# A change to a kernel

A Trainium2 kernel in raw Bass. Each change is traced through the code before it is run; then its result is given, and at the end why.

## The inputs

From the reference program:

~~~python
D_MODEL = 1024
BATCH = 1
SEQ = 512
DEPTH = 1
GRID_W = 64
MEM_LEN = 256
HEAD_DIM = 64
NA_HEADS = 8
NA_WIDTH = NA_HEADS * HEAD_DIM
CONV_WIDTH = D_MODEL - NA_WIDTH
MIX_WIDTH = NA_WIDTH + CONV_WIDTH
CONV_K = 3
NA_WIN_ROWS = 8
NA_WIN_COLS = 16
MEM_HEADS = 4
MEM_HEAD_DIM = 128
MEM_WIDTH = MEM_HEADS * MEM_HEAD_DIM
N_EXPERTS = 16
EC_CAPACITY_FACTOR = 2
EXPERT_FF = 2048
LN_EPS = 1e-5
DN_ALPHA = (2 * DEPTH) ** 0.25
DN_BETA = (8 * DEPTH) ** -0.25
kernel_name = "hybrid_na2d_shortconv_memxattn_ecmoe"
_drawn_inputs = setup_inputs
def setup_inputs(seed: int = 0) -> dict:
    key = jax.random.key(seed)
    ks = jax.random.split(key, 20)
    nrm = lambda k, shape, scale: jax.random.normal(k, shape, jnp.float32) * scale
    L = DEPTH
    return {
        "x": nrm(ks[0], (BATCH, SEQ, D_MODEL), 1.0),
        "mem": nrm(ks[1], (BATCH, MEM_LEN, D_MODEL), 1.0),
        "w_in": nrm(ks[2], (L, D_MODEL, 3 * NA_WIDTH + 3 * CONV_WIDTH), D_MODEL ** -0.5),
        "na_rpb": nrm(ks[3], (L, NA_HEADS, 2 * NA_WIN_ROWS - 1, 2 * NA_WIN_COLS - 1), 0.1),
        "conv_w": nrm(ks[4], (L, CONV_K, CONV_WIDTH), CONV_K ** -0.5),
        "w_mix_out": nrm(ks[5], (L, MIX_WIDTH, D_MODEL), MIX_WIDTH ** -0.5 * DN_BETA),
        "ln1_g": 1.0 + nrm(ks[6], (L, D_MODEL), 0.02),
        "ln1_b": nrm(ks[7], (L, D_MODEL), 0.02),
        "w_mem_q": nrm(ks[8], (L, D_MODEL, MEM_WIDTH), D_MODEL ** -0.5),
        "w_mem_k": nrm(ks[9], (L, D_MODEL, MEM_WIDTH), D_MODEL ** -0.5),
        "w_mem_v": nrm(ks[10], (L, D_MODEL, MEM_WIDTH), D_MODEL ** -0.5),
        "w_mem_out": nrm(ks[11], (L, MEM_WIDTH, D_MODEL), MEM_WIDTH ** -0.5 * DN_BETA),
        "ln2_g": 1.0 + nrm(ks[12], (L, D_MODEL), 0.02),
        "ln2_b": nrm(ks[13], (L, D_MODEL), 0.02),
        "w_router": nrm(ks[14], (L, D_MODEL, N_EXPERTS), D_MODEL ** -0.5),
        "w_exp_gate": nrm(ks[15], (L, N_EXPERTS, D_MODEL, EXPERT_FF), D_MODEL ** -0.5),
        "w_exp_up": nrm(ks[16], (L, N_EXPERTS, D_MODEL, EXPERT_FF), D_MODEL ** -0.5),
        "w_exp_down": nrm(ks[17], (L, N_EXPERTS, EXPERT_FF, D_MODEL), EXPERT_FF ** -0.5 * DN_BETA),
        "ln3_g": 1.0 + nrm(ks[18], (L, D_MODEL), 0.02),
        "ln3_b": nrm(ks[19], (L, D_MODEL), 0.02),
    }
def setup_inputs(seed=0):
    import zlib
    import numpy as np
    out = dict(_drawn_inputs(seed))
    spreads = {}
    factors = {'na_rpb': 8.0,
     'ln1_b': 2.804,
     'ln3_g': 24.741,
     'ln3_b': 24.153,
     'ln2_g': 2.678,
     'ln2_b': 3.719}
    for name, (base, spread) in spreads.items():
        noise = np.random.default_rng([zlib.crc32(name.encode()), seed]).standard_normal(out[name].shape)
        drawn = base * np.exp(spread * noise) if base else spread * noise
        out[name] = __import__('jax').numpy.asarray(drawn.astype(out[name].dtype))
    for name, factor in factors.items():
        out[name] = (out[name] * factor).astype(out[name].dtype)
    return out
~~~

## The kernel

This version passes the check below. Parts that the changes do not touch are left out, as marked.

~~~python
from contextlib import ExitStack
import concourse.bass as bass
import numpy as np
from concourse import mybir
F32 = mybir.dt.float32
F32R = mybir.dt.float32r
ALU = mybir.AluOpType
ACT = mybir.ActivationFunctionType
AX = mybir.AxisListType.X
P = 128
D, S, M = 1024, 512, 256
KT, TT, MT = D // P, S // P, M // P
GRID_W, ROWS = 64, S // 64
# ... lines 14 to 16 left out
E, CAP, FF = 16, 64, 2048
PAIRS = E // 2
ALPHA = float(2 ** 0.25)
EPS = 1e-5
FMIN = float(np.finfo(np.float32).min)
SLOT = 4096
# ... lines 23 to 32 left out
    return "xT" if j in IN_XT else FIRST_SLOT[j]
USED_FIRST = {j: max(m for m in range(j) if m not in (EARLY, SCATTERED) and place(m) == place(j))
              for j in range(FIRST_LOTS, CPP)}
def landings(j):
# ... lines 37 to 43 stand in the diff
C_SWAP = C_BELOW + 128
C_SEL = C_SWAP + 2 * E
C_ALL = C_SEL + 4 * E
def shape_constants():
    c = np.zeros((P, C_ALL), np.float32)
    i = np.arange(P)
    row, at = i % ROWS, i % ROWS * GRID_W + i // ROWS
    c[:, C_ID:C_ID + P] = i[:, None] == i[None, :]
    c[:, C_TRI:C_TRI + P] = at[:, None] <= at[None, :]
    c[:, C_UPTO:C_UPTO + P] = row[:, None] <= row[None, :]
    c[:, C_BELOW:C_BELOW + P] = row[:, None] < row[None, :]
    c[:, C_SWAP:C_SWAP + 2 * E] = i[:, None] == (np.arange(2 * E)[None, :] + E) % (2 * E)
# ... lines 56 to 63 stand in the diff
KIND = (0, 1, 1, 2)
PJ_MK, PJ_MV, PJ_C, PJ_H, PJ_B, PJ_OUT, PJ_MQ = 8, 12, 14, 18, 22, 26, 34
PJ_X1_LOGITS, PJ_ROUTER_T, PJ_ROUTER, PJ_MO = 42, 43, 44, 45
TN_NA, TN_X1, TN_MP, TN_AFF, TN_MASK = 0, 16, 24, 32, 33
# ... lines 68 to 72 left out
EP = 32
PIECES = 32
PIECE_CHUNK = [c for c in range(8) for _ in range(4)]
V_PIECES, MK_PIECES, MV_PIECES, CONV_PIECES = range(8, 12), range(12, 16), range(16, 20), range(20, 32)
PIECE_PJ = list(range(8)) + [None for _ in V_PIECES] + list(range(PJ_MK, PJ_MV)) + [None for _ in MV_PIECES] \
    + list(range(PJ_C, PJ_OUT))
# ... lines 79 to 90 left out
def build(nc, x, x_turned, mem_turned, dense, na_bias, conv_w, ln1_g, ln1_b,
          ln2_g, ln2_b, router, experts, ln3_g, ln3_b, consts, out):
    with ExitStack() as ctx:
        def sb(name, *shape):
            return ctx.enter_context(nc.sbuf_tensor(name, [P, *shape], F32))
        def sem(name):
            return ctx.enter_context(nc.semaphore(name))
        ring = sb("ring", SLOTS * SLOT)
        res = sb("res", TT, D)
        xT = sb("xT", KT, S)
        yt = sb("yt", SLOT)
        work = sb("work", 6 * 512)
        kv = sb("kv", 2048)
        ln = sb("ln", 2, D)
        cst = sb("cst", C_N)
# ... lines 106 to 109 left out
        def parts(name, tensor, at, *shape):
            return nc.alloc_sbuf_tensor_at(name, [P, *shape], F32R, offset=nc.lookup_mloc(tensor).addr + 4 * at)
# ... lines 112 to 140 left out
        ident = cst[:, C_ID:C_ID + P]
        y_acc = xT[:, :, :].rearrange("p k t -> p (k t)").rearrange("p (t d) -> p t d", t=TT)
        xeT = yt[:, 0:1024].rearrange("p (k n) -> p k n", k=KT)
        hidT = yt[:, 1024:1536].rearrange("p (s n) -> p s n", s=4)
        ye = yt[:, 1536:2560]
        scat = yt[:, 2560:3072].rearrange("p (t n) -> p t n", t=TT)
        pick = yt[:, 3072:3584].rearrange("p (t e n) -> p t e n", t=TT, e=2)
        pick_g = yt[:, 3584:4096].rearrange("p (t e n) -> p t e n", t=TT, e=2)
        last_hidT = [hidT, work[:, 0:512].rearrange("p (s n) -> p s n", s=4)]
        last_y = ye[:, 0:512]
        last_rows, last_g, last_b = work[:, 2048:2560], work[:, 2560:3072], kv[:, 512:1024]
        half_sum = kv[:, 1024:1152]
        of_token = cst[:, C_HALF_ROW:C_HALF_ROW + 2 * TT].rearrange("p (t n) -> p t n", t=TT)
        ln3_rows = [work[0:1, 2048:3072], kv[0:1, 1024:2048]]
        silu = [work[:, 512 * b:512 * b + 512] for b in range(2)]
        hid = [work[:, 1024 + 512 * b:1536 + 512 * b] for b in range(2)]
        rank = kv[:, 0:64].rearrange("p (i t e) -> p i t e", i=PAIRS, t=TT)
        gate = kv[:, 64:128].rearrange("p (i t e) -> p i t e", i=PAIRS, t=TT)
        aff = kv[:, 128:192].rearrange("p (t e) -> p t e", t=TT)
# ... lines 160 to 179 stand in the diff
        nmax = [stat[:, 2 * b:2 * b + 2] for b in range(2)]
        ssum = [stat[:, 4 + 2 * b:6 + 2 * b] for b in range(2)]
        rsum = [stat[:, 8 + 2 * b:10 + 2 * b] for b in range(2)]
        bn = stat[:, 12:24].rearrange("p (a n) -> p a n", a=2)
        var_eps = stat[:, 26:27]
        def rstd(t):
            return stat[:, 44 + t:45 + t]
# ... lines 187 to 194 left out
        pj, ps, pt, pv = bank[0:2], bank[2:4], bank[4:6], bank[6:8]
# ... lines 196 to 203 left out
        ln_in = sem("ln_in")
# ... lines 205 to 217 left out
        gate_kept, gathered, xe_kept = sem("gate_kept"), sem("gathered"), sem("xe_kept")
# ... lines 219 to 221 left out
        turned = sem("turned")
        turn_kept = [sem(f"turn_kept{b}") for b in range(2)]
# ... lines 224 to 229 left out
        var_ready, gained, rstd_ready, normed = (sem(n) for n in ("var_ready", "gained", "rstd_ready", "normed"))
        vec = sem("vec")
        logits_done, lmaxed, lexped, aff_ready, chosen_ready, ranked = (
            sem(n) for n in ("logits_done", "lmaxed", "lexped", "aff_ready", "chosen_ready", "ranked"))
# ... lines 234 to 243 stand in the diff
        scat_turned, scat_kept, last_ye, last_mixed, last_kept = (
            sem(n) for n in ("scat_turned", "scat_kept", "last_ye", "last_mixed", "last_kept"))
        slots_found, slots_kept, ln_spread, ln_halved, rows_laid = (
# ... lines 247 to 314 left out
        def _(sp):
# ... lines 316 to 320 left out
            def load_rooms(j, rooms, landed):
                for row, cols, room in rooms:
                    sp.dma_start(room, exp_src(0, j)[:, row, cols]).then_inc(landed, 16)
# ... lines 324 to 356 left out
            for c, done in ((6, 15), (7, 19), (CH_OUT, 23), (CH_OUT + 1, 27)):
                sp.wait_ge(lo_split, done)
                load_pre(c)
            sp.wait_ge(maxed, NU - 1)
            sp.dma_start(res[:], x.rearrange("(t p) d -> p t d", p=P)).then_inc(res_in, 16)
# ... lines 362 to 377 left out
            sp.dma_start(late, consts[:, C_N:C_ALL]).then_inc(late_in, 16)
# ... lines 379 to 386 left out
            sp.wait_ge(turned, TN_MASK + 1)
            sp.wait_ge(above_ready, 1)
            load_rooms(EARLY, early_in_choice, early_in)
            sp.wait_ge(normed, 2 * TT)
# ... lines 391 to 400 left out
            for row, to in zip((ln3_g, ln3_b), ln3_rows):
                sp.dma_start(to, row).then_inc(ln_in, 16)
# ... lines 403 to 415 left out
            for t in range(TT):
                sp.wait_ge(normed, 2 * TT + t + 1)
# ... lines 418 to 421 left out
        def _(pool):
            nc.gpsimd.memset(neg_half, -0.5).then_inc(half_set, 1)
            for a in range(2):
                k = slice(4 * a, 4 * a + 4)
                pool.wait_ge(first_hi, a + 1)
                nc.gpsimd.tensor_tensor(piece[:, 0, 1, k, :], raw_piece(0)[:, k, :], piece[:, 0, 0, k, :].bitcast(F32),
                                        ALU.subtract).then_inc(first_lo, 1)
            def out_low(g):
# ... lines 430 to 433 left out
                nc.gpsimd.tensor_tensor(lo, raw, hi.bitcast(F32), ALU.subtract).then_inc(out_lo_pool, 1)
            for p in range(1, PIECES):
                pool.wait_ge(hi_split, p)
                nc.gpsimd.tensor_tensor(piece[:, p % 2, 1, :, :], raw_piece(p), piece[:, p % 2, 0, :, :].bitcast(F32),
                                        ALU.subtract).then_inc(lo_split, 1)
# ... lines 439 to 441 left out
            def inverse_std(n):
                pool.wait_ge(var_ready, n + 1)
                nc.gpsimd.tensor_tensor(rstd(n % TT), var_eps, neg_half, ALU.pow).then_inc(rstd_ready, 1)
            for g in POOL_GROUPS[len(POOL_EARLY):]:
                out_low(g)
            for n in range(2 * TT):
                inverse_std(n)
                for g in range(2 * n, min(2 * n + 2, MQ_GROUPS)):
                    k = slice(2 * g, 2 * g + 2)
                    pool.wait_ge(mq_hi_split, g + 1)
                    nc.gpsimd.tensor_tensor(mq_w[1][:, k, :], pre_chunk(CH_MQ)[:, k, :], mq_w[0][:, k, :].bitcast(F32),
                                            ALU.subtract).then_inc(mq_lo_split, 1)
                if n == TT - 1:
                    for h in range(MO_GROUPS):
# ... lines 456 to 461 stand in the diff
                                        ALU.mult).then_inc(y_started, 1)
            pool.wait_ge(ln_in, 32 * 3)
            for a in range(2):
                nc.gpsimd.partition_broadcast(ln[:, a, :], ln3_rows[a]).then_inc(ln_spread, 1)
# ... lines 466 to 482 left out
        def _(act):
            def load_ln(g, b):
                act.dma_start(ln[:, 0, :], g.to_broadcast([P, D])).then_inc(ln_in, 16)
                act.dma_start(ln[:, 1, :], b.to_broadcast([P, D])).then_inc(ln_in, 16)
# ... lines 487 to 491 left out
            def split(p):
# ... lines 493 to 498 left out
                nc.scalar.activation(piece[:, p % 2, 0, :, :], raw_piece(p), ACT.Copy).then_inc(hi_split, 1)
            def keep_turn(n, dst):
                act.wait_ge(turned, n + 1)
                nc.scalar.activation(dst, pt[n % 2][:, :].rearrange("p (a b) -> p a b", a=4), ACT.Copy)\
                    .then_inc(turn_kept[n % 2], 1)
            def keep_proj(n, dst, width=512):
                act.wait_ge(projected, n + 1)
                nc.scalar.activation(dst, pj[n % 2][:, 0:width], ACT.Copy).then_inc(proj_kept[n % 2], 1)
            def split_x(k):
                act.wait_ge(x_in[k // 2], 16)
                nc.scalar.activation(x_hi[:, k, :], x_raw[:, k, :], ACT.Copy).then_inc(x_hi_kept, 1)
            def split_first(a):
                k = slice(4 * a, 4 * a + 4)
                act.wait_ge(first_in, 16)
                nc.scalar.activation(piece[:, 0, 0, k, :], raw_piece(0)[:, k, :], ACT.Copy).then_inc(first_hi, 1)
# ... lines 514 to 521 left out
            nc.scalar.activation(edge_x[0].rearrange("p k (s t) -> p k s t", s=2), edge_tokens(x_raw), ACT.Copy)                .then_inc(edge_hi_kept, 1)
# ... lines 523 to 535 left out
            for a in range(2):
                k = slice(4 * a, 4 * a + 4)
                nc.scalar.activation(m_hi[:, k, :], memT[:, k, :], ACT.Copy).then_inc(mem_hi_split, 1)
# ... lines 539 to 541 left out
            for a in range(2):
                nc.scalar.activation(vp[:, a, :], px[a][:, :], ACT.Copy).then_inc(v_kept_act, 1)
            def keep_att(hp):
                act.wait_ge(pv_done, 4 * hp + 4)
                nc.scalar.activation(y_hi[:, hp, :], pv[hp % 2][:, :], ACT.Copy).then_inc(att_hi, 1)
            def split_out(g):
                raw, hi, _ = out_group(g)
                nc.scalar.activation(hi, raw, ACT.Copy).then_inc(out_hi, 1)
            for u in range(NU):
                act.wait_ge(maxed, u + 1)
                if u >= 2:
                    act.wait_ge(turned, TN_NA + u - 1)
# ... lines 554 to 566 left out
                for n in FILL[u]:
# ... lines 568 to 574 left out
                    elif n >= PJ_B:
                        act.wait_ge(conv_gated, n - PJ_B + 1)
                        nc.scalar.activation(y_hi[:, 4 + n - PJ_B, :], pj[n % 2][:, :], ACT.Copy).then_inc(conv_hi, 1)
# ... lines 578 to 601 left out
            for g in range(MQ_GROUPS):
                k = slice(2 * g, 2 * g + 2)
                nc.scalar.activation(mq_w[0][:, k, :], pre_chunk(CH_MQ)[:, k, :], ACT.Copy).then_inc(mq_hi_split, 1)
            def keep_x1(t):
                for a in range(2):
                    n = TN_X1 + 2 * t + a
                    act.wait_ge(turned, n + 1)
                    nc.scalar.activation(x_hi[:, 4 * a:4 * a + 4, P * t:P * t + P],
                                         pt[n % 2][:, :].rearrange("p (a b) -> p a b", a=4), ACT.Copy).then_inc(x1_hi, 1)
            def mem_exp(v):
                b = v % 2
                act.wait_ge(maxed, NU + v + 1)
                act.wait_ge(turned, TN_MP + v - 1 if v >= 2 else TN_NA + NU)
# ... lines 615 to 632 left out
            for h in range(MH):
                keep_proj(PJ_MQ + 4 + h, cq[:, h, 256:512], 256)
                nc.scalar.activation(mo_w[0][:, h, :], pre_chunk(CH_MO)[:, h, :], ACT.Copy).then_inc(mo_hi_split, 1)
            keep_proj(PJ_X1_LOGITS, x1_logits)
            keep_proj(PJ_ROUTER_T, router_t)
            act.wait_ge(normed, TT)
            load_ln(ln2_g, ln2_b)
            for v in range(MU):
                if v >= 2:
                    act.wait_ge(pv_done, NU + v - 1)
                keep_turn(TN_MP + v, prT[v % 2])
                if v + 2 < MU:
                    mem_exp(v + 2)
# ... lines 646 to 653 stand in the diff
                act.wait_ge(exp_used, i * CPP + (CPE * e + 4 * g + 3))
                nc.scalar.activation(silu[g], bank[2 * g][:, :], ACT.Silu).then_inc(silu_done, 1)
            def keep_hidden(i, e, g, to):
                act.wait_ge(hid_turned, i * 4 + (2 * e + g + 1))
                nc.scalar.activation(to, bank[4][:, :].rearrange("p (s n) -> p s n", s=4), ACT.Copy).then_inc(hidT_kept, 1)
            def experts(i, last=False):
                for e in range(1 if last else 2):
# ... lines 661 to 665 left out
                    if last:
                        nc.scalar.activation(last_y, bank[5][:, :], ACT.Copy).then_inc(last_ye, 1)
                        act.wait_ge(ln_spread, 2)
                        for a, to in enumerate((last_g, last_b)):
                            for n in range(2):
                                h = slice(64 * n, 64 * n + 64)
                                nc.scalar.activation(to[h, :], ln[h, a, 512 * n:512 * n + 512], ACT.Copy).then_inc(ln_halved, 1)
                        continue
                    for n in range(2):
                        nc.scalar.activation(ye[64 * e:64 * e + 64, 512 * n:512 * n + 512],
                                             bank[5][64 * n:64 * n + 64, :], ACT.Copy).then_inc(ye_kept, 1)
# ... lines 677 to 683 left out
        def _(pe):
            def turn(n, blocks):
                if n >= 2:
                    pe.wait_ge(turn_kept[n % 2], n // 2)
                for a, (src, rows, cols) in enumerate(blocks):
                    mm = nc.tensor.transpose(pt[n % 2][0:cols, a * P:a * P + rows], src, ident[0:rows, 0:rows])
                mm.then_inc(turned, 1)
# ... lines 691 to 704 left out
            def keep_clock(n):
                for _ in range(n):
                    nc.tensor.matmul(pv[0][:, 0:128], ident, cst[:, 0:128], start=True, stop=True)
            def turns_kept(n):
                for b in range(2):
                    pe.wait_ge(turn_kept[b], n // 2 + 1)
            def v_from_x(p):
                hi, lo = (piece[:, p % 2, h].rearrange("p k n -> p (k n)").rearrange("p (k n) -> p k n", k=2)
                          for h in range(2))
                k0 = 2 * (p - V_PIECES[0])
# ... lines 715 to 772 left out
            def mem_v(p):
                hi, lo = (piece[:, p % 2, h].rearrange("p k n -> p (k n)").rearrange("p (k n) -> p k n", k=2)
                          for h in range(2))
                k0 = 2 * (p - MV_PIECES[0])
# ... lines 777 to 796 left out
            def na_scores(u):
# ... lines 798 to 803 left out
                for j in range(2):
                    h = slice(64 * j, 64 * j + 64)
                    at = M * (u % 2)
# ... lines 807 to 868 left out
            def turn_res(first, t, done):
                pe.wait_ge(normed, done)
# ... lines 871 to 910 left out
            def mem_pv(v):
                t, hp = divmod(v, 2)
                n = TN_MP + v
                pe.wait_ge(turn_kept[n % 2], n // 2 + 1)
# ... lines 915 to 942 left out
            def router_through_x1():
                n = PJ_X1_LOGITS
                pe.wait_ge(proj_kept[n % 2], n // 2)
                pe.wait_ge(router_scaled, 1)
# ... lines 947 to 951 left out
                router_products(n, lambda k: pre_chunk(CH_MO_T)[:, k, :], True, True).then_inc(projected, 1)
            def router_turned():
                n = PJ_ROUTER
# ... lines 955 to 961 stand in the diff
            turn_res(TN_X1, 3, 4)
            mem_scores(0)
            mem_scores(1)
# ... lines 965 to 981 left out
            for part, o in enumerate((o_hi, o_lo)):
                for h in range(MH):
                    mm = nc.tensor.matmul(ps[1][EP * h:EP * h + EP, :], wo_router[:, h, :], o[:, h, :].bitcast(F32),
# ... lines 985 to 996 stand in the diff
            pe.wait_ge(aff_ready, 1)
            turn(TN_AFF, [(aff[:, 2 * b:2 * b + 2, :].rearrange("p t e -> p (t e)"), P, 2 * E) for b in range(2)])
# ... lines 999 to 1029 stand in the diff
                elif first and j == EARLY:
                    pe.wait_ge(early_in, 16 * len(early))
                elif first and j == SCATTERED:
                    pe.wait_ge(scattered_in, 16 * len(scattered))
                elif first and j in IN_XT:
                    pe.wait_ge(xT_in, 16 * (IN_XT.index(j) + 2))
                elif first:
# ... lines 1037 to 1041 left out
            def turn_scat():
                pe.wait_ge(picked, PAIRS + 1)
# ... lines 1044 to 1095 left out
            def scatter_before(i, cs):
                for c in cs:
# ... lines 1098 to 1100 left out
                    else:
                        pe.wait_ge(mix_kept, i * MIX + (c - MIX))
                    mm = nc.tensor.matmul(pv[(c + 1) % 2][:, :], scat[:, t, :], ye[:, 512 * n:512 * n + 512],
                                          start=True, stop=True)
# ... lines 1105 to 1114 stand in the diff
                        if not first:
                            pe.wait_ge(mix_kept, i * MIX)
                        for t in range(TT):
                            mm = nc.tensor.transpose(pv[0][:, P * t:P * t + P], pick_g[:, t].rearrange("p e n -> p (e n)"),
                                                     ident)
                        mm.then_inc(mixed, 1)
                    for g in range(2):
                        if not first or e:
                            pe.wait_ge(hid_ready, i * 4 + (2 * e + g - 1))
# ... lines 1124 to 1134 stand in the diff
                                pe.wait_ge(xe_kept, i * 2 + 2)
# ... lines 1136 to 1141 stand in the diff
                                                          exp_rhs(j, first, k, c), start=kk == 0, stop=kk == KT - 1)
                                if first and k == 1 and j in [USED_FIRST[m] for m in IN_HALVES]:
                                    mm.then_inc(half_used, 1)
# ... lines 1145 to 1167 left out
                    for g in range(2):
# ... lines 1169 to 1172 left out
                        if e and g == 0:
                            pe.wait_ge(half_picked, i + 2)
# ... lines 1175 to 1195 left out
        def _(dve):
            links = [0]
            def link(ins):
                links[0] += 1
                ins.then_inc(vec, 1)
                dve.wait_ge(vec, links[0])
            def keep_turn(n, dst):
                dve.wait_ge(turned, n + 1)
                nc.vector.tensor_copy(dst, pt[n % 2][:, :].rearrange("p (a b) -> p a b", a=4))\
                    .then_inc(turn_kept[n % 2], 1)
            nc.vector.memset(kv[:, 0:512], 1.0).then_inc(ones_set, 1)
# ... lines 1207 to 1211 left out
            nc.vector.tensor_tensor(edge_x[1].rearrange("p k (s t) -> p k s t", s=2), edge_tokens(x_raw),
                                    edge_x[0].rearrange("p k (s t) -> p k s t", s=2).bitcast(F32), ALU.subtract)                .then_inc(edge_lo_kept, 1)
# ... lines 1214 to 1220 left out
            def taps(m, second):
                y, u = taps_out[:, m, :], uT[:, m, :]
                def add(to, of, tap):
# ... lines 1224 to 1286 left out
            def variance(t, nth):
                link(nc.vector.bn_aggr(mv_of(t), bn.rearrange("p a n -> p (a n)")))
                if nth:
                    dve.wait_ge(rstd_ready, nth)
                nc.vector.tensor_scalar(var_eps, mv_of(t)[:, 1:2], EPS, None, ALU.add).then_inc(var_ready, 1)
            def gain(buf, t, nth):
                dve.wait_ge(ln_in, 32 * (nth // TT + 1))
                row = buf[:, t, :]
                nc.vector.scalar_tensor_tensor(row, row, mv_of(t)[:, 0:1], ln[:, 0, :], ALU.subtract, ALU.mult)\
                    .then_inc(gained, 1)
            def shift(buf, t, nth):
                dve.wait_ge(gained, nth + 1)
                dve.wait_ge(rstd_ready, nth + 1)
                row = buf[:, t, :]
                nc.vector.scalar_tensor_tensor(row, row, rstd(t), ln[:, 1, :], ALU.mult, ALU.add).then_inc(normed, 1)
# ... lines 1302 to 1307 left out
            def scale_router():
# ... lines 1309 to 1313 left out
                last.then_inc(router_scaled, 1)
# ... lines 1315 to 1322 left out
            def x1_low(t):
                for a in range(2):
                    n = TN_X1 + 2 * t + a
                    dve.wait_ge(x1_hi, 2 * t + a + 1)
                    nc.vector.tensor_tensor(y_lo[:, 4 * a:4 * a + 4, P * t:P * t + P],
                                            pt[n % 2][:, :].rearrange("p (a b) -> p a b", a=4),
                                            x_hi[:, 4 * a:4 * a + 4, P * t:P * t + P].bitcast(F32), ALU.subtract)\
                        .then_inc(turn_kept[n % 2], 1)
# ... lines 1331 to 1340 left out
            def mem_max(v):
# ... lines 1342 to 1345 left out
                nc.vector.tensor_scalar(nmax[b], nmax[b], float(P) ** -0.5, None, ALU.mult).then_inc(maxed, 1)
            mem_max(0)
            mem_max(1)
            def mem_low(v):
                t, hp = divmod(v, 2)
                at = (slice(None), slice(2 * hp, 2 * hp + 2), slice(P * t, P * t + P))
                dve.wait_ge(mem_hi, v + 1)
                nc.vector.tensor_tensor(o_lo[at], pv[v % 2][:, 0:256].rearrange("p (j n) -> p j n", j=2),
                                        o_hi[at].bitcast(F32), ALU.subtract).then_inc(att_kept[v % 2], 1)
            normalise(NU)
            for v in range(MU):
# ... lines 1357 to 1375 left out
                if v == 5:
                    norm(res, t, TT + t)
            variance(1, TT + 1)
            gain(res, 1, TT + 1)
            mem_low(MU - 1)
            add_half(PJ_MO, 2, 0)
            shift(res, 1, TT + 1)
            add_half(PJ_MO, 2, 1)
            variance(2, TT + 2)
            gain(res, 2, TT + 2)
# ... lines 1386 to 1403 stand in the diff
            link(nc.vector.tensor_reduce(lmax, aff, AX, ALU.max))
            nc.vector.tensor_tensor(aff, aff, per_tile(lmax), ALU.subtract).then_inc(lmaxed, 1)
            dve.wait_ge(lexped, 1)
            link(nc.vector.tensor_reduce(lsum, aff, AX, ALU.add))
# ... lines 1408 to 1420 stand in the diff
                if r == rounds - 1:
                    nc.vector.max(top8, values).then_inc(lists_ready, 1)
                    break
# ... lines 1424 to 1445 stand in the diff
            in_pairs = [ranked_tok[:, a, :].rearrange("p (t i e) -> p t i e", t=TT, e=2) for a in range(2)]
            link(nc.vector.tensor_tensor(rank.rearrange("p i t e -> p t i e"), in_pairs[0], in_pairs[1], ALU.add))
            ranks = cst[:, C_RANK:C_RANK + CAP]
            ranks = bass.AP(ranks.tensor, ranks.offset, [list(ranks.ap[0]), [0, 2 * TT], [1, CAP]])
            one = pick.rearrange("p t e n -> p (t e) n")
            one_g = pick_g.rearrange("p t e n -> p (t e) n")
            def picks(i):
                def by_slot(a):
                    v = a[:, bass.ds(i, 1)]
                    return bass.AP(v.tensor, v.offset, [list(v.ap[0]), [1, 2 * TT], [0, CAP]])
                nc.vector.tensor_tensor(one, ranks, by_slot(rank), ALU.is_equal).then_inc(half_picked, 1)
                dve.wait_ge(half_picked, i + 1)
                nc.vector.tensor_tensor(one_g, one, by_slot(gate), ALU.mult).then_inc(picked, 1)
            def norm_sums(t):
                for a in range(2):
                    link(nc.vector.bn_stats(bn[:, a, :], y_acc[:, t, 512 * a:512 * a + 512]))
                norm(y_acc, t, 2 * TT + t)
            def keep_gathered(i):
                for a in range(2):
                    dve.wait_ge(gathered, i * 2 + (a + 1))
                    nc.vector.tensor_copy(xeT[:, 4 * a:4 * a + 4, :], pv[a][:, :].rearrange("p (k n) -> p k n", k=4))\
                        .then_inc(xe_kept, 1)
            def experts(i, last=False):
                def gated_twice():
                    v, w = pick[:, :, 0:1, :], gate[:, LAST, :, 0:1]
                    nc.vector.tensor_tensor(
                        pick_g, bass.AP(v.tensor, v.offset, [list(v.ap[0]), [2 * CAP, TT], [0, 2], [1, CAP]]),
                        bass.AP(w.tensor, w.offset, [list(w.ap[0]), [2, TT], [0, 2], [0, CAP]]), ALU.mult).then_inc(picked, 1)
                def keep_scat():
                    dve.wait_ge(scat_turned, 1)
                    nc.vector.tensor_copy(scat, pv[0][:, :].rearrange("p (t n) -> p t n", t=TT)).then_inc(scat_kept, 1)
                def keep_slots():
                    dve.wait_ge(slots_found, 1)
                    nc.vector.tensor_tensor(half_row[:, :], pv[1][:, 0:1], cst[:, C_HALF:C_HALF + 1], ALU.add)
                    nc.vector.tensor_copy(slot_gate, pv[1][:, 1:2]).then_inc(slots_kept, 1)
                def set_half_sum():
# ... lines 1482 to 1485 left out
                    nc.vector.tensor_scalar(half_sum, half_sum, 0.5, None, ALU.mult).then_inc(half_sum_set, 1)
                def add_last(t):
                    dve.wait_ge(last_mixed, t + 1)
                    for n in range(2):
                        y = y_acc[:, t, 512 * n:512 * n + 512]
                        nc.vector.tensor_tensor(y, pv[n][:, :], y, ALU.add).then_inc(last_kept, 1)
                if last:
                    nc.vector.tensor_copy(of_token[:, :, 1:2], gate[:, LAST, :, 1:2]).then_inc(gates_set, 1)
# ... lines 1494 to 1497 left out
                for e in range(2):
                    if e and last:
                        dve.wait_ge(y_started, 2)
                    elif e:
                        dve.wait_ge(mixed, i * MIX + 1)
                        nc.vector.tensor_copy(scat, pv[0][:, :].rearrange("p (t n) -> p t n", t=TT)).then_inc(mix_kept, 1)
                        picks(i + 1)
                    for g in range(2):
# ... lines 1506 to 1513 left out
                        else:
                            nc.vector.tensor_tensor(hid[g], bank[2 * g + 1][:, :], silu[g], ALU.mult).then_inc(hid_ready, 1)
# ... lines 1516 to 1524 left out
                keep_gathered(i + 1)
                dve.wait_ge(y_started, 2)
                for c in range(2 * TT):
                    t, n = divmod(c, 2)
# ... lines 1529 to 1537 stand in the diff
            dve.wait_ge(exp_used, LAST * CPP + CPP)
            link(nc.vector.bn_stats(bn[:, 0, :], bank[5][:, :]))
            nc.vector.bn_aggr(half_mv, bn[:, 0, :]).then_inc(half_stats, 1)
            dve.wait_ge(halves_joined, 1)
            dve.wait_ge(half_stats, 1)
            nc.vector.tensor_copy(row_mv[:, 0:1], bank[4][:, 0:1])
            link(nc.vector.tensor_scalar(row_mv[:, 1:2], bank[4][:, 1:2], EPS, None, ALU.add))
            link(nc.vector.tensor_tensor(row_off, half_mv[:, 0:1], row_mv[:, 0:1], ALU.subtract))
            nc.vector.scalar_tensor_tensor(row_var, row_off, row_off, row_mv[:, 1:2], ALU.mult, ALU.add).then_inc(row_var_ready, 1)
            dve.wait_ge(ln_halved, 4)
            nc.vector.scalar_tensor_tensor(last_rows, bank[5][:, :], row_mv[:, 0:1], last_g, ALU.subtract, ALU.mult)\
# ... lines 1549 to 1551 left out
            nc.vector.scalar_tensor_tensor(last_rows, last_rows, row_rstd, last_b, ALU.mult, ALU.add).then_inc(rows_normed, 1)
# ... lines 1553 to 1562 left out
def bias_table(rpb):
    i = np.arange(P)
    x = np.arange(16)
    cols = [np.where(x < 8, x, 48 + x)] + [16 * n - 8 + x for n in (1, 2, 3)]
# ... lines 1567 to 1587 left out
    return np.stack([c.reshape(P, SLOT) for c in chunks])
# ... lines 1589 to 1618 left out
~~~

## The check

Each version is built for the chip and then run in the instruction-level simulator with its race detector on. The run must end, and the outputs must be finite and agree with the reference within bounds. A version can fail by a data race, a semaphore race, a deadlock, NaN or inf, wrong values, a read of memory that it has not written, or a refusal by the build. The simulator fills memory that was never written with NaN and refuses most reads of bytes that still belong to an earlier tile. The race detector takes semaphore waits and drains, with what follows from them, as order. Queue order serves between TensorE's matmuls and transposes, except in the row-tile case below; on another engine it does not order a compute instruction's write after an earlier compute instruction's read, whatever the distance. It also counts as data races, when nothing orders them, two engines on one PSUM bank and 32-partition quadrant, reads included; two matmuls from different row tiles of one tiling mode into one bank and quadrant; and two Pool instructions in which different Q7 cores both read or both write the same 16 partitions, the cores being counted from each operand's start partition. A wait on an engine's compute instruction covers its earlier compute instructions. Most reads of SBUF or PSUM bytes last written under another tensor's name are refused, padding included.

## Change 1, to the kernel above

~~~diff
--- before.py
+++ after.py
@@ -37,7 +37,7 @@
     return sum(2 if m in IN_HALVES else 1 for m in FIRST_SLOT if m <= j and FIRST_SLOT[m] == FIRST_SLOT[j])
 C_ID, C_TRI, C_ONE, C_RANK = 0, 128, 256, 384
 C_SUM = C_RANK + CAP
-C_HALF_ROW = C_SUM + 2 * E
+C_HALF_ROW = C_SUM + E
 C_HALF = C_HALF_ROW + 2 * 4
 C_N = C_HALF + 1
 C_UPTO, C_BELOW = C_N, C_N + 128
@@ -56,8 +56,7 @@
     c[:, C_SEL:C_SEL + 4 * E] = i[:, None] % E == np.arange(4 * E)[None, :] % E
     c[:, C_ONE:C_ONE + P] = 1
     c[:, C_RANK:C_RANK + CAP] = np.arange(1, CAP + 1)
-    for n, of in enumerate((1, ALPHA)):
-        c[:, C_SUM + n * E:C_SUM + n * E + E] = np.where(i[:, None] % EP == np.arange(E)[None, :], of, 0)
+    c[:, C_SUM:C_SUM + E] = i[:, None] % EP == np.arange(E)[None, :]
     c[:, C_HALF_ROW:C_HALF_ROW + 2 * TT:2] = 2 * (P * np.arange(TT)[None, :] + i[:, None])
     c[:, C_HALF] = i // 64
     return c
@@ -160,20 +159,23 @@
         mask_tok = kv[:, 192:320].rearrange("p (a n) -> p a n", a=2)
         ranked_tok = kv[:, 320:448].rearrange("p (a n) -> p a n", a=2)
         halves = slice(0, 2 * E)
-        afft, left = work[halves, 0:256], work[halves, 256:512]
+        left = work[halves, 256:512]
         lists, least = work[halves, 512:513 + CAP], work[halves, 580:581 + CAP]
         chosen = work[halves, 1024:1536].rearrange("p (a n) -> p a n", a=2)
-        threshold, above, above_of = work[halves, 700:701], work[halves, 704:705], kv[halves, 448:512]
+        threshold, above = work[halves, 700:701], work[halves, 704:705]
         late = yt[:, 0:C_ALL - C_N]
         def late_const(at, width):
             return late[:, at - C_N:at - C_N + width]
+        tri_r, one_r = parts("tri_r", cst, C_TRI, P), parts("one_r", cst, C_ONE, P)
+        mask_r, above_r = parts("mask_r", kv, 192, 2, TT * E), parts("above_r", kv, 448, 64)
+        upto_r, below_r = parts("upto_r", yt, C_UPTO - C_N, P), parts("below_r", yt, C_BELOW - C_N, P)
         router_w = wr[:, 0:KT * EP].rearrange("p (k e) -> p k e", k=KT)
         ln2_cols = [wr[:, KT * EP + KT * n:KT * EP + KT * n + KT] for n in range(2)]
         router_t, x1_logits, o_logits = work[:, 0:512], work[:, 512:1024], work[:, 1024:1536]
         wo_router = work[:, 0:MH * EP].rearrange("p (h e) -> p h e", h=MH)
         biased = work[:, 0:KT * EP].rearrange("p (k e) -> p k e", k=KT)
         col_sums = stat[:, 64:96]
-        sum_groups = [cst[:, C_SUM + n * E:C_SUM + n * E + E] for n in range(2)]
+        sum_groups = cst[:, C_SUM:C_SUM + E]
         router_sums = stat[:, 64:96].rearrange("p (a e) -> p a e", a=2)
         def mv_of(t):
             return stat[:, 96 + 2 * t:98 + 2 * t]
@@ -234,10 +236,13 @@
         half_picked, picked, mixed, mix_kept = (sem(n) for n in ("half_picked", "picked", "mixed", "mix_kept"))
         silu_done, hid_ready, hid_turned, hidT_kept, ye_kept = (
             sem(n) for n in ("silu_done", "hid_ready", "hid_turned", "hidT_kept", "ye_kept"))
+        tables_rounded, gt_ready, two_gathered, two_kept, half_one = (
+            sem(n) for n in ("tables_rounded", "gt_ready", "two_gathered", "two_kept", "half_one"))
+        last_scaled, last_shifted = sem("last_scaled"), sem("last_shifted")
         stored = sem("stored")
         mem_v_used, mem_hi_split, mem_lo_split = sem("mem_v_used"), sem("mem_hi_split"), sem("mem_lo_split")
-        router_scaled, x1_part_done, o_logits_done, o_logits_kept = (
-            sem(n) for n in ("router_scaled", "x1_part_done", "o_logits_done", "o_logits_kept"))
+        router_scaled, o_logits_done, o_logits_kept = (
+            sem(n) for n in ("router_scaled", "o_logits_done", "o_logits_kept"))
         late_in, top_round, lists_ready, swapped, above_ready = (
             sem(n) for n in ("late_in", "top_round", "lists_ready", "swapped", "above_ready"))
         last_in = {j: [sem(f"last_in{j}_{n}") for n in range(count)] for j, count in LAST_PARTS.items()}
@@ -456,6 +461,14 @@
                         pool.wait_ge(mo_hi_split, h + 1)
                         nc.gpsimd.tensor_tensor(mo_w[1][:, h, :], pre_chunk(CH_MO)[:, h, :],
                                                 mo_w[0][:, h, :].bitcast(F32), ALU.subtract).then_inc(mo_lo_split, 1)
+            row = res[:, TT - 1, :]
+            pool.wait_ge(rstd_ready, 2 * TT)
+            pool.wait_ge(ln_in, 32 * 2)
+            nc.gpsimd.tensor_scalar(row, row, mv_of(TT - 1)[:, 0:1], rstd(TT - 1), ALU.subtract, ALU.mult).then_inc(last_scaled, 1)
+            pool.wait_ge(last_scaled, 1)
+            nc.gpsimd.tensor_tensor(row, row, ln[:, 0, :], ALU.mult).then_inc(gained, 1)
+            pool.wait_ge(gained, 2 * TT)
+            nc.gpsimd.tensor_tensor(row, row, ln[:, 1, :], ALU.add).then_inc(normed, 1)
             pool.wait_ge(exp_used, IN_XT[-1] + 1)
             for a in range(2):
                 nc.gpsimd.tensor_scalar(y_acc[:, 2 * a:2 * a + 2, :], res[:, 2 * a:2 * a + 2, :], ALPHA, None,
@@ -646,8 +659,10 @@
                 if v:
                     keep_mem(v - 1)
             keep_mem(MU - 1)
-            act.wait_ge(o_logits_done, 1)
-            nc.scalar.activation(o_logits, ps[1][:, :], ACT.Copy).then_inc(o_logits_kept, 1)
+            act.wait_ge(late_in, 16)
+            for to, of in ((tri_r, cst[:, C_TRI:C_TRI + P]), (one_r, cst[:, C_ONE:C_ONE + P]),
+                           (upto_r, late_const(C_UPTO, P)), (below_r, late_const(C_BELOW, P))):
+                nc.scalar.activation(to[:, :], of, ACT.Copy).then_inc(tables_rounded, 1)
             act.wait_ge(lmaxed, 1)
             nc.scalar.activation(aff, aff, ACT.Exp).then_inc(lexped, 1)
             def keep_silu(i, e, g):
@@ -955,7 +970,7 @@
                 for b in range(2):
                     pe.wait_ge(proj_kept[b], (n + 1 - b) // 2)
                 for h in range(MH):
-                    nc.tensor.matmul(pj[n % 2][:, E * h:E * h + E], router_t[:, P * h:P * h + P], sum_groups[0],
+                    nc.tensor.matmul(pj[n % 2][:, E * h:E * h + E], router_t[:, P * h:P * h + P], sum_groups,
                                      start=True, stop=True)
                 nc.tensor.matmul(pj[n % 2][:, E * MH:E * MH + 2 * E], cst[:, C_ONE:C_ONE + P], col_sums, start=True,
                                  stop=True).then_inc(projected, 1)
@@ -985,12 +1000,9 @@
                                           start=part == 0, stop=part == 1)
             mm.then_inc(o_logits_done, 1)
             for t in range(TT):
-                mm = nc.tensor.matmul(ps[0][:, E * t:E * t + E], x1_logits[:, P * t:P * t + P], sum_groups[1], start=True,
-                                      stop=True)
-            mm.then_inc(x1_part_done, 1)
-            pe.wait_ge(o_logits_kept, 1)
-            for t in range(TT):
-                mm = nc.tensor.matmul(ps[1][:, E * t:E * t + E], o_logits[:, P * t:P * t + P], sum_groups[0], start=True,
+                if t % 2 == 0:
+                    pe.wait_ge(o_logits_kept, t // 2 + 1)
+                mm = nc.tensor.matmul(ps[0][:, E * t:E * t + E], o_logits[:, P * t:P * t + P], sum_groups, start=True,
                                       stop=True)
             mm.then_inc(logits_done, 1)
             keep_clock(10)
@@ -999,31 +1011,38 @@
             keep_clock(7)
             for r in range(CAP // 8 - 1):
                 pe.wait_ge(top_round, r + 1)
-                keep_clock(3)
+                keep_clock(3 if r < CAP // 8 - 2 else 1)
             pe.wait_ge(lists_ready, 1)
             pe.wait_ge(late_in, 16)
             nc.tensor.matmul(ps[0][halves, 0:1 + CAP], late_const(C_SWAP, 2 * E)[halves, :], lists, start=True, stop=True)\
                 .then_inc(swapped, 1)
             keep_clock(5)
-            pe.wait_ge(chosen_ready, 1)
-            turn(TN_MASK, [(chosen[:, a, P * b:P * b + P], 2 * E, P) for a in range(2) for b in range(2)])
+            pe.wait_ge(turn_kept[TN_MASK % 2], TN_MASK // 2)
+            for a, ready in enumerate((gt_ready, chosen_ready)):
+                pe.wait_ge(ready, 1)
+                for b in range(2):
+                    at = P * (2 * a + b)
+                    mm = nc.tensor.transpose(pt[TN_MASK % 2][:, at:at + 2 * E], chosen[:, a, P * b:P * b + P], ident[halves, halves])
+            mm.then_inc(turned, 1)
+            pe.wait_ge(tables_rounded, 4)
             pe.wait_ge(above_ready, 1)
             pe.wait_ge(turn_kept[TN_MASK % 2], TN_MASK // 2 + 1)
             ranks = ps[1][:, 0:2 * TT * E].rearrange("p (a n) -> p a n", a=2)
             n = TT * E
-            nc.tensor.matmul(ranks, cst[:, C_TRI:C_TRI + P], mask_tok, start=True, stop=False)
+            nc.tensor.matmul(ranks, tri_r[:, :], mask_r[:, :, :], start=True, stop=False)
             for d in range(1, TT):
-                nc.tensor.matmul(ranks[:, :, E * d:n], late_const(C_UPTO, P), mask_tok[:, :, 0:n - E * d], start=False, stop=False)
-                nc.tensor.matmul(ranks[:, :, 0:n - E * d], late_const(C_BELOW, P), mask_tok[:, :, E * d:n], start=False, stop=False)
-            nc.tensor.matmul(ranks[:, 1, :], cst[halves, C_ONE:C_ONE + P], above_of, start=False, stop=True).then_inc(ranked, 1)
+                nc.tensor.matmul(ranks[:, :, E * d:n], upto_r[:, :], mask_r[:, :, 0:n - E * d], start=False, stop=False)
+                nc.tensor.matmul(ranks[:, :, 0:n - E * d], below_r[:, :], mask_r[:, :, E * d:n], start=False, stop=False)
+            nc.tensor.matmul(ranks[:, 1, :], one_r[halves, :], above_r[halves, :], start=False, stop=True).then_inc(ranked, 1)
             keep_clock(6)
-            def gather(k0, k1):
+            def gather(k0, k1, wait_halves=False):
                 for k in range(k0, k1):
                     for t in range(TT):
+                        if wait_halves and k == k0 and t == TT // 2:
+                            pe.wait_ge(half_picked, 1)
                         mm = nc.tensor.matmul(pv[k // 4][:, P * (k % 4):P * (k % 4) + P], res[:, t, P * k:P * k + P],
                                               pick[:, t].rearrange("p e n -> p (e n)"), start=t == 0, stop=t == TT - 1)
-                if k1 % 4 == 0:
-                    mm.then_inc(gathered, 1)
+                mm.then_inc(*((gathered, 1) if k1 % 4 == 0 else (two_gathered, 1)))
             def expert_in(i, j, first, last=False):
                 if last:
                     pe.wait_ge(one_in[j % SLOTS], 16 * (j // SLOTS + 1))
@@ -1105,10 +1124,10 @@
                     mm.then_inc(mixed, 1)
             def pair(i, first=False, last=False):
                 if first:
-                    pe.wait_ge(half_picked, 1)
+                    pe.wait_ge(half_one, 1)
                     pe.wait_ge(normed, 2 * TT)
-                    gather(0, 4)
-                    gather(4, 5)
+                    gather(0, 2, wait_halves=True)
+                    gather(2, 4)
                 for e in range(2):
                     if e and not last:
                         pe.wait_ge(picked, i + 1)
@@ -1124,11 +1143,11 @@
                         for n in range(4):
                             j = CPE * e + 4 * g + n
                             if j == 0:
-                                pe.wait_ge(xe_kept, i * 2 + 1)
-                                if not first:
+                                if first:
+                                    pe.wait_ge(two_kept, 1)
+                                else:
+                                    pe.wait_ge(xe_kept, i * 2 + 1)
                                     pe.wait_ge(xe_kept, i * 2 + 2)
-                            if j == 1 and first:
-                                gather(5, 8)
                             if j in (2, 3) and not first:
                                 scatter_before(i, range(TT) if j == 2 else range(TT, 2 * TT))
                             if j == 2:
@@ -1136,6 +1155,10 @@
                             expert_in(i, j, first, last)
                             for k in range(4):
                                 kk = 4 * (n // 2) + k
+                                if first and j == 0 and k == 2:
+                                    pe.wait_ge(xe_kept, 1)
+                                if first and j == 1 and k == 2:
+                                    gather(4, 8)
                                 for c in range(2):
                                     mm = nc.tensor.matmul(bank[2 * g + n % 2][64 * c:64 * c + 64, :],
                                                           xeT[:, kk, 64 * e:64 * e + 64],
@@ -1386,18 +1409,19 @@
             for a in range(2):
                 add_half(PJ_MO, 3, a)
             variance(3, TT + 3)
-            shift(res, 2, TT + 2)
-            lg = ps[0][:, 0:TT * E].rearrange("p (t e) -> p t e", t=TT)
+            dve.wait_ge(o_logits_done, 1)
+            for a in range(2):
+                at = slice(256 * a, 256 * a + 256)
+                nc.vector.scalar_tensor_tensor(o_logits[:, at], x1_logits[:, at], ALPHA, ps[1][:, at], ALU.mult, ALU.add)\
+                    .then_inc(o_logits_kept, 1)
             def per_tile(a, step=1):
                 return bass.AP(a.tensor, a.offset, [list(a.ap[0]), [step, TT], [0, E]])
             def per_expert(n):
                 v = router_sums[:, n, :]
                 return bass.AP(v.tensor, v.offset, [list(v.ap[0]), [0, TT], [1, E]])
             link(nc.vector.tensor_tensor(aff, per_expert(0), per_tile(mv_of(0), 2), ALU.mult))
-            dve.wait_ge(x1_part_done, 1)
-            link(nc.vector.tensor_tensor(aff, lg, aff, ALU.subtract))
             dve.wait_ge(logits_done, 1)
-            link(nc.vector.tensor_tensor(aff, ps[1][:, 0:TT * E].rearrange("p (t e) -> p t e", t=TT), aff, ALU.add))
+            link(nc.vector.tensor_tensor(aff, ps[0][:, 0:TT * E].rearrange("p (t e) -> p t e", t=TT), aff, ALU.subtract))
             dve.wait_ge(rstd_ready, 2 * TT)
             link(nc.vector.tensor_tensor(aff, aff, per_tile(rstd(0)), ALU.mult))
             link(nc.vector.tensor_tensor(aff, aff, per_expert(1), ALU.add))
@@ -1408,13 +1432,9 @@
             link(nc.vector.reciprocal(lrec, lsum))
             nc.vector.tensor_tensor(aff, aff, per_tile(lrec), ALU.mult).then_inc(aff_ready, 1)
             dve.wait_ge(aff_ready, 1)
-            nc.vector.tensor_copy(gate.rearrange("p i t e -> p t i e"), aff.rearrange("p t (i e) -> p t i e", e=2))\
-                .then_inc(gate_kept, 1)
-            gain(res, TT - 1, 2 * TT - 1)
             link(nc.vector.memset(lists[:, 0:1], 2.0))
             dve.wait_ge(turned, TN_AFF + 1)
-            nc.vector.tensor_copy(afft, pt[TN_AFF % 2][halves, 0:256]).then_inc(turn_kept[TN_AFF % 2], 1)
-            dve.wait_ge(turn_kept[TN_AFF % 2], TN_AFF // 2 + 1)
+            afft = pt[TN_AFF % 2][halves, 0:256]
             rounds = CAP // 8
             for r in range(rounds):
                 top8, values = lists[:, 8 * r + 1:8 * r + 9], left if r else afft
@@ -1424,22 +1444,32 @@
                 link(nc.vector.max(top8, values))
                 nc.vector.match_replace(left, top8, values, -1.0).then_inc(top_round, 1)
                 dve.wait_ge(top_round, r + 1)
+            def shift_half(t, a):
+                row, cols = res[:, t, 512 * a:512 * a + 512], slice(512 * a, 512 * a + 512)
+                return nc.vector.scalar_tensor_tensor(row, row, rstd(t), ln[:, 1, cols], ALU.mult, ALU.add)
+            dve.wait_ge(gained, 2 * TT - 1)
+            dve.wait_ge(rstd_ready, 2 * TT - 1)
+            shift_half(TT - 2, 0).then_inc(last_shifted, 1)
             dve.wait_ge(lists_ready, 1)
             dve.wait_ge(swapped, 1)
             other = ps[0][halves, 0:1 + CAP]
             other = bass.AP(other.tensor, other.offset + CAP, [list(other.ap[0]), [-1, 1 + CAP]])
             link(nc.vector.tensor_tensor(least, lists, other, ALU.min))
             link(nc.vector.tensor_reduce(threshold, least, AX, ALU.max))
-            link(nc.vector.tensor_scalar(chosen[:, 0, :], afft, threshold, None, ALU.is_gt))
+            nc.vector.tensor_scalar(chosen[:, 0, :], afft, threshold, None, ALU.is_gt).then_inc(gt_ready, 1)
             nc.vector.tensor_scalar(chosen[:, 1, :], afft, threshold, None, ALU.is_equal).then_inc(chosen_ready, 1)
+            dve.wait_ge(gt_ready, 1)
             link(nc.vector.tensor_reduce(above, chosen[:, 0, :], AX, ALU.add))
             dve.wait_ge(late_in, 16)
-            nc.vector.tensor_scalar(above_of, late_const(C_SEL, TT * E)[halves, :], above, None, ALU.mult).then_inc(above_ready, 1)
+            nc.vector.tensor_scalar(above_r[halves, :], late_const(C_SEL, TT * E)[halves, :], above, None, ALU.mult).then_inc(above_ready, 1)
             dve.wait_ge(turned, TN_MASK + 1)
-            nc.vector.tensor_copy(mask_tok.rearrange("p a (b n) -> p a b n", b=2),
+            nc.vector.tensor_copy(mask_r[:, :, :].rearrange("p a (b n) -> p a b n", b=2),
                                   pt[TN_MASK % 2][:, :].rearrange("p (a b n) -> p a b n", a=2, b=2)[:, :, :, 0:2 * E])\
                 .then_inc(turn_kept[TN_MASK % 2], 1)
-            shift(res, TT - 1, 2 * TT - 1)
+            dve.wait_ge(last_shifted, 1)
+            shift_half(TT - 2, 1).then_inc(normed, 1)
+            nc.vector.tensor_copy(gate.rearrange("p i t e -> p t i e"), aff.rearrange("p t (i e) -> p t i e", e=2))\
+                .then_inc(gate_kept, 1)
             dve.wait_ge(ranked, 1)
             dve.wait_ge(turn_kept[TN_MASK % 2], TN_MASK // 2 + 1)
             link(nc.vector.tensor_tensor(ranked_tok, ps[1][:, 0:2 * TT * E].rearrange("p (a n) -> p a n", a=2), mask_tok, ALU.mult))
@@ -1529,9 +1559,26 @@
                     dve.wait_ge(mixed, i * MIX + (c + 2))
                     y = y_acc[:, t, 512 * n:512 * n + 512]
                     nc.vector.tensor_tensor(y, pv[(c + 1) % 2][:, :], y, ALU.add).then_inc(mix_kept, 1)
-            dve.wait_ge(gate_kept, 1)
-            picks(0)
-            keep_gathered(0)
+            def first_picks():
+                for a, done in enumerate((half_one, half_picked)):
+                    at = slice(4 * a, 4 * a + 4)
+                    v = rank[:, 0:1, 2 * a:2 * a + 2, :]
+                    by_slot = bass.AP(v.tensor, v.offset, [list(v.ap[0]), [1, 4], [0, CAP]])
+                    of = bass.AP(ranks.tensor, ranks.offset, [list(ranks.ap[0]), [0, 4], [1, CAP]])
+                    nc.vector.tensor_tensor(one[:, at, :], of, by_slot, ALU.is_equal).then_inc(done, 1)
+                dve.wait_ge(half_one, 1)
+                dve.wait_ge(half_picked, 1)
+                dve.wait_ge(gate_kept, 1)
+                v = gate[:, 0:1]
+                by_slot = bass.AP(v.tensor, v.offset, [list(v.ap[0]), [1, 2 * TT], [0, CAP]])
+                nc.vector.tensor_tensor(one_g, one, by_slot, ALU.mult).then_inc(picked, 1)
+            first_picks()
+            dve.wait_ge(two_gathered, 1)
+            nc.vector.tensor_copy(xeT[:, 0:2, :], pv[0][:, 0:256].rearrange("p (k n) -> p k n", k=2)).then_inc(two_kept, 1)
+            dve.wait_ge(gathered, 1)
+            nc.vector.tensor_copy(xeT[:, 2:4, :], pv[0][:, 256:512].rearrange("p (k n) -> p k n", k=2)).then_inc(xe_kept, 1)
+            dve.wait_ge(gathered, 2)
+            nc.vector.tensor_copy(xeT[:, 4:8, :], pv[1][:, :].rearrange("p (k n) -> p k n", k=4)).then_inc(xe_kept, 1)
             with dve.Fori(0, LAST) as i:
                 experts(i)
             experts(LAST, last=True)
~~~

### Trace

1. Hunks in order.
- `C_HALF_ROW` moves by E; the constants' `C_SUM` block is now one 16-wide group.
- `afft` leaves work. `tri_r`, `one_r`, `mask_r`, `above_r`, `upto_r`, `below_r` are F32R views over cst, kv and yt.
- New semaphores include `gt_ready`, `two_gathered`, `two_kept`, `half_one`, `last_scaled`, `last_shifted`; `x1_part_done` goes.
- Pool normalises row 3 of res, incrementing `gained` and `normed`.
- ACT drops the o_logits copy and rounds four tables.
- PE: logits go into ps[0] only, the mask is transposed in two halves, rank matmuls use F32R, and gather is split 0–2, 2–4, 4–8.
- DVE: adds ALPHA * x1_logits, reads `afft` in PSUM, shifts row 2 in halves, moves the gate copy, and adds `first_picks` and three xeT copies.

2. Constants. `C_SUM` = 384 + 64 = 448, `C_HALF_ROW` = 464, `C_HALF` = 472, `C_N` = 473. The layout stays contiguous, and both the host table and `sum_groups` use the new width.

3. Logits. Does DVE see x1_logits? `dve.wait_ge(o_logits_done, 1)` is the wait. In `router_turned`, PE waits `proj_kept[b], (n + 1 - b) // 2` with n = 44, that is 22 on both banks; turn 42 is the 22nd even keep. That function's call site is left out, but `wo_router` overwrites `router_t`, which it reads. Half a = 0 fills columns 0–255, which t = 0, 1 read after `o_logits_kept` 1; t = 2, 3 wait for 2. The products land in ps[0] while DVE reads ps[1], so the banks differ. The value is ALPHA * x1 + o, summed, minus the mean term: the old sum regrouped.

4. Pool row 3. Can `gained` be met by the wrong increment? DVE's `gain(res, 2, TT + 2)` gives 7 and is followed by `variance(3, TT + 3)`, whose `var_ready` 8 Pool needs before `rstd_ready` 8. Pool's increment is therefore always the eighth, and DVE's `gained` wait of 7 has one meaning. `normed` 7 and 8 may come in either order, but no printed waiter asks for 7. Both ln rows are guarded by `pool.wait_ge(ln_in, 32 * 2)`. Pool's later broadcast into ln waits for 96, which SP issues after `normed` 8.

5. Row 2. Half 0 increments `last_shifted`; half 1 follows `dve.wait_ge(last_shifted, 1)` and increments `normed`. A wait on half 1 covers half 0, and the gather reads res only after 2 * TT.

6. `afft` in PSUM. TN_AFF = 32 uses pt[0], TN_MASK = 33 uses pt[1]. The lost increment is on `turn_kept[0]`; the printed mask wait is `turn_kept[1]` ≥ 16. VectorE may read PSUM, each instruction has only one PSUM tensor input, and PE's clock matmuls go to pv[0]. Any left-out wait on `turn_kept[0]` cannot be judged.

7. Mask transposes. PE waits `gt_ready` for a = 0 and `chosen_ready` for a = 1. Output columns are 0, 128, 256, 384, each 32 wide, matching the old block order. DVE writes chosen[:, 1] while PE reads chosen[:, 0], which are disjoint SBUF columns.

8. F32R tables. ACT waits `late_in`, then writes each view in place; PE waits `tables_rounded` 4. Offsets in yt are 0–127 and 128–255; C_SWAP begins at 256, so DVE's later C_SEL and PE's C_SWAP reads keep their yt bytes. Zeros, ones and small counts survive rounding. The waits before the `late` DMA are left out.

9. Is `mask_tok` a stale name? DVE writes `mask_r` over kv columns 192–319, then reads `mask_tok`, a kv slice, in the `ranked_tok` product. Order is closed by `dve.wait_ge(turn_kept[TN_MASK % 2], TN_MASK // 2 + 1)`. The values are the same bits, but the read goes through kv after a write through the view. Read literally, the check's rule on names touches this. How a view placed at kv's own address is attributed is not shown by a printed line, so this stays a second suspect, kind G.

10. First picks. `half_one` covers t = 0, 1 and `half_picked` 1 covers t = 2, 3. PE waits `half_one`, and inside the gather waits `half_picked` at k = 0, t = 2. For k = 1 and later everything is covered. `picks(i + 1)` then counts `half_picked` from 2, so the totals agree.

11. Gather by hand. The destination is `pv[k // 4][:, P * (k % 4):...]`.
- `gather(0, 2, wait_halves=True)`: k = 0, 1 write pv[0] columns 0–255; the last matmul increments `two_gathered`.
- `gather(2, 4)`: k = 2, 3 write pv[0] columns 256–511, then increment `gathered`.
- Between them PE has no wait. `pe.wait_ge(two_kept, 1)` stands only in the j == 0 branch, after both gathers.

12. DVE beside that. `dve.wait_ge(two_gathered, 1)` is followed by `nc.vector.tensor_copy(xeT[:, 0:2, :], pv[0][:, 0:256]...)`, on all 128 partitions. Is this copy ordered with the k = 2, 3 matmuls? The copy waits for the k = 1 matmul only; `dve.wait_ge(gathered, 1)` comes after it. The eight matmuls of `gather(2, 4)` wait for nothing from DVE. So PE writes bank pv[0] while VectorE may read it, in all four quadrants. Disjoint columns do not help: the Trainium skill, on PSUM, says that a different address in the same bank and quadrant still collides and that the hardware does not arbitrate. The check counts this pair as a data race.

13. Remaining places. `gather(4, 8)` at j = 1, k = 2 writes pv[1] while DVE copies pv[0][:, 256:512], and PE has already waited `xe_kept` 1. The last copy reads pv[1] after `gathered` 2. No cycle shows: of DVE, j = 0 needs only `two_kept` and `xe_kept` 1, both reachable before `gather(4, 8)`.

14. Weighing. The unordered pair on pv[0] is present in every schedule, because no semaphore joins the first xeT copy to `gather(2, 4)`. The `mask_tok` read comes earlier in time but rests on how the view is attributed. The forecast is a data race on PSUM bank pv[0], with G as the alternative.

Verdict before the run: it fails with a data race (chance of passing: 8 in 100).

### Result

The version read memory that it had not written, or went out of bounds.

~~~text
RuntimeError: Attempt to read data for sbuf tensor kv (id: 11) accessed memory that's potentially conflicting with
  - mask_r_74 (line 110, 
~~~

## Trying a fix

Step 9: the cut message refuses a read under kv of bytes written as mask_r_74, and `mask_tok` is the only printed such reader. Reading `mask_r` bitcast to F32 supplies the name. Step 12's pv[0] race also needs closing: PE must wait for `two_kept` before `gather(2, 4)`.

~~~diff
--- before.py
+++ after.py
@@ -1128,4 +1128,5 @@
                     pe.wait_ge(normed, 2 * TT)
                     gather(0, 2, wait_halves=True)
+                    pe.wait_ge(two_kept, 1)
                     gather(2, 4)
                 for e in range(2):
@@ -1473,5 +1474,6 @@
             dve.wait_ge(ranked, 1)
             dve.wait_ge(turn_kept[TN_MASK % 2], TN_MASK // 2 + 1)
-            link(nc.vector.tensor_tensor(ranked_tok, ps[1][:, 0:2 * TT * E].rearrange("p (a n) -> p a n", a=2), mask_tok, ALU.mult))
+            link(nc.vector.tensor_tensor(ranked_tok, ps[1][:, 0:2 * TT * E].rearrange("p (a n) -> p a n", a=2),
+                                         mask_r[:, :, :].bitcast(F32), ALU.mult))
             in_pairs = [ranked_tok[:, a, :].rearrange("p (t i e) -> p t i e", t=TT, e=2) for a in range(2)]
             link(nc.vector.tensor_tensor(rank.rearrange("p i t e -> p t i e"), in_pairs[0], in_pairs[1], ALU.add))
~~~

The product now reads the same 128 columns under the name that wrote them, in the same [P, 2, 64] shape. The new PE wait is reachable: the copy needs only `two_gathered` and `first_picks`, which ask nothing of `gather(2, 4)`. What remains is a left-out reader of the ones block in cst, now written as `one_r`, or a left-out wait on `turn_kept[0]`. Neither shows in print, so passing is more likely than not. Chance of passing: 76 in 100.

The patched version passed the check.

The run confirms that the patched version passes; no chip ran it. The new name leaves the read's address and bits unchanged, so there the program does the same. The wait closes a real PSUM hazard and gives up the overlap of the first xeT copy with `gather(2, 4)`; the `two_kept` wait at j == 0 is now redundant. Both hunks ran together, so neither is proven alone. The forecast's remaining risks were guesses at left-out lines.

## Why change 1 failed

The rule that decides the first fault is the check's own: most reads of SBUF or PSUM bytes last written under another tensor's name are refused. `parts` makes `mask_r` a tensor of its own through `nc.alloc_sbuf_tensor_at`. Before the change both write and read went through `mask_tok`. On a chip the masks are 0 and 1 in 4-byte words at one address, so the read would return the same values: only the checker objects.

The trace in hindsight. Step 9 reached the cause and step 14 ranked it second. Step 9 held that no printed line shows how the view is attributed, yet `parts` passes its own name to `nc.alloc_sbuf_tensor_at(name, ...)`, and the check states the refusal outright.

The order was also printed: `half_one` is incremented after `rank` is computed from `ranked_tok`, and PE waits for `half_one` before its first gather. The refused read therefore comes before the pv[0] collision of step 12 could, and step 14 should have put it first.

Steps 11 and 12 hold by the code. No run reported that race: the failing run stopped at the refused read, and the patched version already had the wait. Step 13 has a slip that changes nothing: the copy of `pv[0][:, 256:512]` is the one that raises `xe_kept` to 1, so it has ended once PE has waited for that and does not run beside `gather(4, 8)`.

To carry over. When a write is moved to a second tensor laid over the same SBUF bytes, list every later read of that range and check that each uses the name that wrote last; correct ordering and equal bits do not satisfy this check.
